# A change to a kernel

A Trainium2 kernel in raw Bass. Each change is traced through the code before it is run; then its result is given, and at the end why.

## The inputs

From the reference program:

~~~python
D_MODEL = 1024
BATCH = 1
SEQ = 1024
DEPTH = 1
DEC_BATCH = 8
DEC_SEQ = 1
PAST_LEN = 4096
PAGE_SIZE = 128
GLA_HEADS = 4
GLA_DK = 64
GLA_DV = 128
GLA_GATE_RANK = 16
GLA_GATE_TEMP = 16.0
GLA_CHUNK = 64
NSA_HEADS = 8
NSA_KV_HEADS = 2
NSA_GROUP = NSA_HEADS // NSA_KV_HEADS
NSA_HEAD_DIM = 64
CMP_LEN = 32
CMP_STRIDE = 16
CMP_HIDDEN = 128
SEL_BLOCK = 64
SEL_TOPK = 16
WINDOW = 512
NSA_QBLK = 64
D_FF = 4 * D_MODEL
EPS = 1e-6
NEG_SCORE = -1e9
FORCE_SCORE = 1e9
GLA_QK_W = GLA_HEADS * GLA_DK
GLA_V_W = GLA_HEADS * GLA_DV
NSA_Q_W = NSA_HEADS * NSA_HEAD_DIM
NSA_KV_W = NSA_KV_HEADS * NSA_HEAD_DIM
MIX_WIDTH = GLA_V_W + NSA_Q_W
IN_SIZES = (GLA_QK_W, GLA_QK_W, GLA_V_W, GLA_V_W, GLA_GATE_RANK, NSA_Q_W, 6 * NSA_KV_W, 3 * NSA_HEADS)
IN_WIDTH = 2 * GLA_QK_W + 2 * GLA_V_W + GLA_GATE_RANK + NSA_Q_W + 6 * NSA_KV_W + 3 * NSA_HEADS
kernel_name = 'hymba_gla_nsa_sandwich_decoder_step'
~~~

The reference program's inputs, by name, type and shape:

~~~text
x_prompt: float32 [1, 1024, 1024]
x_sample: float32 [8, 1, 1024]
cache_nsa_kv: float32 [1, 320, 128, 4, 2, 64]
state_nsa_win: float32 [1, 8, 512, 2, 2, 64]
state_gla: float32 [1, 8, 4, 64, 128]
page_table: int32 [8, 32]
norm_mix_pre: float32 [1, 1024]
norm_mix_post: float32 [1, 1024]
w_in: float32 [1, 1024, 2856]
w_gla_gate: float32 [1, 16, 256]
b_gla_gate: float32 [1, 256]
gla_norm: float32 [1, 128]
w_cmpk_1: float32 [1, 32, 64, 128]
pe_cmpk: float32 [1, 32, 64]
w_cmpk_2: float32 [1, 128, 64]
w_cmpv_1: float32 [1, 32, 64, 128]
pe_cmpv: float32 [1, 32, 64]
w_cmpv_2: float32 [1, 128, 64]
w_out: float32 [1, 1024, 1024]
norm_ffn_pre: float32 [1, 1024]
norm_ffn_post: float32 [1, 1024]
w_ff_up: float32 [1, 1024, 4096]
w_ff_down: float32 [1, 4096, 1024]
~~~

## The kernel

This version passes the check below. Parts that the changes do not touch are left out, as marked.

~~~python
from contextlib import ExitStack
import concourse.bass as bass
from concourse import mybir
FP32 = mybir.dt.float32
INT32 = mybir.dt.int32
ALU = mybir.AluOpType
ACT = mybir.ActivationFunctionType
AX = mybir.AxisListType
ds = bass.ds
D = 1024
T = 1024
B = 8
N = T + B
P = 128
KD = D // P
CH = N // 3
PAST = 4096
PAGE = 128
NPAGES = PAST // PAGE
WIN = 512
GH, DK, DV = 4, 64, 128
CHUNK = 64
H, KVH, HD = 8, 2, 64
G = H // KVH
CLEN, CSTR, CHID = 32, 16, 128
# ... lines 26 to 31 left out
QT = T // P
# ... lines 33 to 36 left out
Z_GQ, Z_GK, Z_GV, Z_GR, Z_Q, Z_KV, Z_SM = 0, 2, 4, 8, 12, 16, 22
NCP = (T - CLEN) // CSTR + 1
NCS = (PAST + 1 - CLEN) // CSTR + 1
NSELS = PAST // SELB + 1
RSEL, RWIN, RCMP = 1024, 640, 119
class Chain:
    def __init__(self, eng, sem):
        self.eng, self.sem, self.base, self.k = eng, sem, 0, 0
    def enter(self, i, per):
        self.start, self.per = self.k, per
        self.base, self.k = i * per + self.k, 0
    def leave(self, rounds):
        assert self.k == self.per, (self.k, self.per)
        self.base, self.k = 0, self.start + rounds * self.per
# ... lines 51 to 61 left out
    M.X = sb("X", [P, QT, D])
    M.hT = sb("hT", [P, KD, N])
    M.Zf = sb("Z", [P, 24 * N])
    M.Z = M.Zf[:, :].rearrange("p (a n) -> p a n", n=N)
    M.ring = sb("ring", [P, 4096])
    M.wt = M.ring[:, :].rearrange("p (s k c) -> p s k c", s=2, c=P)
    M.srow = sb("srow", [P, 4128])
    M.misc = sb("misc", [P, 2560])
    M.Xs = M.misc[0:B, 0:D]
    M.rows = M.srow[:, 0:2 * D].rearrange("p (a d) -> p a d", a=2)
    M.norm_steps = 0
    M.dense = None
    M.ident = sb("ident", [P, P])
    M.ones = sb("ones", [P, P])
    M.nw = sb("nw", [P, 2, KD])
    M.eps = sb("eps", [P, 1])
    M.one = sb("one", [P, 1])
    M.gn = sb("gn", [P, 1])
    M.bg = sb("bg", [P, 2])
    M.wg = sb("wg", [RANK, 256])
    M.gt = sb("gt", [P, QT, NGATE])
    M.sg = sb("sg", [B, 3, B])
    M.zs = sb("zs", [P, 22, B])
    M.pn = sb("pn", [1, 2 * H])
    M.pages = M.Z[:, Z_Q, 0:B * NPAGES].bitcast(INT32)
    M.idx = sb("idx", [P, B * 8], mybir.dt.uint32)
    M.PS = ctx.enter_context(nc.psum_tensor("PS", [P, 8, 512], FP32))
    M.wsm = M.Zf[:, 23 * N:23 * N + KD * (RANK + NGATE)].rearrange("p (k c) -> p k c", k=KD)
    M.mid_steps = 0
    M.sems = {}
    def sem(name):
        if name not in M.sems:
            M.sems[name] = ctx.enter_context(nc.semaphore(name))
        return M.sems[name]
    M.sem = sem
# ... lines 97 to 123 left out
HN = N // 2
# ... lines 125 to 131 left out
    def __init__(self, M, kinds, parts, sums, before=None):
# ... lines 133 to 136 left out
        self.ahead, self.last = (), None
        self.s1, self.s2, self.s4 = (sums[:, i * 512:(i + 1) * 512].rearrange("p (k c) -> p k c", c=P) for i in range(3))
        self.base = dict(prod=0, act=0, dve=0, sums=0, load=[0, 0]) if before is None else before.end()
# ... lines 140 to 228 left out
        self.nc, self.M, self.use, self.front, self.back, self.early = nc, M, use, front, back, early
# ... lines 230 to 235 left out
        self.st = M.Zf[:, 9728:9728 + 4 * (QT + 1)].rearrange("p (a t) -> p a t", a=4)
# ... lines 237 to 263 left out
        nc, M, n, t = self.nc, self.M, self.toks(i), self.order[i]
        last = len(self.M.dense.kinds) - 1
# ... lines 266 to 310 left out
def phase_norms(nc, M, A, O, block, norm):
    NT, dense, use, front, back = QT + 1, M.dense, norm.use, norm.front, norm.back
    toks, junk, diag, st = norm.toks, norm.junk, norm.diag, norm.st
# ... lines 314 to 353 left out
    def _(pe):
        def turn_back(i):
# ... lines 356 to 439 left out
def sample_constants(M):
    K = M.K = Mem()
    at = 760
    def take(n, rows=P):
# ... lines 444 to 447 left out
    K.post, K.biasw, K.cmat = take(512), take(P), take(P)
    K.Qz = take(B * 32).rearrange("p (b x) -> p b x", b=B)
    K.selr, K.cmpb, K.gsum = take(32), take(NCS), take(16, 16)
    K.grow = take(2 * B // 2).rearrange("p (r q) -> p r q", r=2)
    K.gcm, K.slcol, K.rowc, K.winc = take(B // 2, 16), take(1), take(2), take(1)
    K.spare = at
# ... lines 454 to 460 stand in the diff
def gate_pair(M, a):
    return M.hT[:, 2 * a:2 * a + 2, HN:N]
# ... lines 463 to 466 left out
def phase_project(nc, M, A, O):
    NP, HT2, S, G4 = 11, T // 2, M.sem, H // KVH
# ... lines 469 to 479 left out
    K = sample_constants(M)
    M.pe = M.misc[:, 192:224].rearrange("p (v j) -> p v j", v=2)
    M.w2 = M.misc[:, 224:352].rearrange("p (v d) -> p v d", v=2)
    M.slope = M.misc[:, 608:616].rearrange("p (k g) -> p k g", k=KVH)
    M.qsc = M.misc[:, 616:620]
    M.nsl = M.misc[:, 620:628].rearrange("p (g k x) -> p g k x", g=G4, k=KVH)
    M.tri = M.misc[:, 628:756]
    M.eg = M.misc[:, 2400:2416].rearrange("p (b a) -> p b a", a=2)
    M.ends = M.misc[:, 2432:2464].rearrange("p (a c) -> p a c", a=2)
    M.state = Xf[:, 0:2048].rearrange("p (b a v) -> p b a v", b=B, a=2)
    M.w1 = M.ring[:, :].rearrange("p (v j f) -> p v j f", v=2, f=CHID)
# ... lines 491 to 495 left out
    st = M.Zf[:, (Z_Q + 2) * N:(Z_Q + 2) * N + 1536].rearrange("p (s c) -> p s c", s=2)
# ... lines 497 to 500 left out
    neg, soft_r, g_ready = S("gate_negabs"), S("gate_soft"), S("gate_ready")
    consts, scan, dlr, exr, qkr = S("mid_consts"), S("scan_ready"), S("dl_ready"), S("decays_ready"), S("qk_ready")
    turned, rows = S("kv_turned"), [S("kv_rows_act"), S("kv_rows_dve")]
# ... lines 504 to 516 left out
    def cols(t):
# ... lines 518 to 522 left out
    with nc.Block() as block_:
        @block_.sync
        def _(sp):
            def store(t):
# ... lines 527 to 580 left out
        def _(pool):
            def constants():
# ... lines 583 to 588 left out
                pool.wait_ge(consts, 4)
                pool.affine_select(out=M.tri[:, CHUNK:P], in_=M.tri[:, CHUNK:P], compare_op=ALU.is_ge, fill=0.0,
                                   base=-CHUNK, pattern=[[0, CHUNK]], channel_multiplier=1).then_inc(consts, 1)
# ... lines 592 to 599 stand in the diff
                pool.memset(K.gsum, 1.0).then_inc(sconst, 1)
                g4 = K.gsum.rearrange("p (g x) -> p g x", x=G4)
                pool.wait_ge(sconst, 7)
                pool.affine_select(out=g4, in_=g4, compare_op=ALU.is_ge, fill=0.0, base=0,
# ... lines 604 to 607 left out
            def keep_values(t):
# ... lines 609 to 611 left out
                pool.tensor_copy(M.Z[:, Z_KV + 5, cols(t)], st[:, t % 2, 640:768]).then_inc(vcop, 1)
# ... lines 613 to 767 left out
        def _(dve):
# ... lines 769 to 822 left out
            def gated(h):
                dve.wait_ge(sgm, h + 1)
                dve.wait_ge(S("gains_loaded"), 64)
# ... lines 826 to 838 left out
            def sample_consts_2():
                dve.wait_ge(sconst, 9)
                dve.wait_ge(slr, H)
                ch(nc.vector.tensor_tensor(K.t16.rearrange("p (b h) -> p b h", b=2),
                                           K.selr[:, 0:16].rearrange("p (b h) -> p b h", b=2),
                                           M.slope.rearrange("p k g -> p (k g)").rearrange("p (b h) -> p b h", b=1)
                                           .to_broadcast([P, 2, H]), ALU.mult))
                ch(nc.vector.reduce_sum(K.slcol, K.t16, AX.X))
# ... lines 847 to 853 stand in the diff
                ch(nc.vector.tensor_scalar(K.rowc, K.rowc, K.slcol, None, ALU.mult))
                nc.vector.tensor_scalar(K.biasw, K.biasw, K.slcol, None, ALU.mult)
                nc.vector.tensor_scalar(K.cmpb, K.cmpb, K.slcol, None, ALU.mult)
            def page_rows():
                pages = M.Z[:, Z_Q + 1, 0:B * NPAGES]
                ch(nc.vector.tensor_tensor(K.offrow, K.offrow, M.ident[:, :], ALU.mult))
# ... lines 860 to 871 stand in the diff
            nc.vector.tensor_tensor(t2, h22, t1, ALU.subtract).then_inc(hsum, 1)
            dve.wait_ge(hsum, 2)
            nc.vector.tensor_tensor(t3, t2, h11, ALU.subtract).then_inc(hsum, 1)
            nc.vector.tensor_tensor(t4, h21, t2, ALU.subtract).then_inc(hsum, 1)
# ... lines 876 to 918 left out
def phase_mid(nc, M, A, O):
    S, K, G4 = M.sem, M.K, H // KVH
# ... lines 921 to 923 left out
    x2 = Xf[:, 2048:5120].rearrange("p (v h r n) -> p v h r n", v=2, h=3, r=8)
# ... lines 925 to 937 left out
    M.hb = M.misc[:, 604:606]
    M.kcT, M.vcp = M.misc[:, 0:NCP], M.misc[:, 64:64 + P]
    hid = M.misc[:, 352:352 + 4 * NCP].rearrange("p (v h n) -> p v h n", v=2, h=2)
    RS, RW, RC = M.srow[:, 0:RSEL], M.srow[:, RSEL:RSEL + RWIN], M.srow[:, RSEL + RWIN:RSEL + RWIN + RCMP]
    DS, OB, X, VT, KT = 0, 2, 4, 6, 7
# ... lines 943 to 949 left out
    conv, hbr, hidr, kv_r = (S(x) for x in ("cmp_conv", "cmp_bias", "cmp_hid", "cmp_kv"))
    tm, step = S("template_step"), S("mid_step")
    def cols(t):
# ... lines 953 to 955 left out
    with nc.Block() as block:
# ... lines 957 to 964 left out
        def _(pool):
# ... lines 966 to 978 left out
            def templates(i):
                r, pat, base = ((RS, [[1, RSEL]], -(T - P)), (RW, [[1, RWIN]], -WIN), (RC, [[CSTR, RCMP]], CLEN - 1 - (T - P)))[i]
# ... lines 981 to 1014 left out
        def _(pe):
# ... lines 1016 to 1058 left out
            def outputs(t):
# ... lines 1060 to 1078 left out
            def turn_back(t):
# ... lines 1080 to 1197 left out
        def _(dve):
            ch = Chain(dve, step)
            ch.k = M.mid_steps
            def mask(t):
# ... lines 1202 to 1232 left out
            def sums(t):
# ... lines 1234 to 1282 left out
def gather_rows(pool, M, A, ns):
    cache = A["cache_nsa_kv"][0].rearrange("g (m r) w h d -> (g m) (r w h d)", r=4)
# ... lines 1285 to 1290 stand in the diff
    CMP, SEL, WINB = 0, 1, 2
    places = ([(M.Zf, 4096 + i * PW) for i in range(4)] + [(M.X[:, :, :].rearrange("p a n -> p (a n)"), i * PW) for i in range(4)]
              + [(M.Zf, 16512), (M.ring, 0), (M.srow, 2048), (M.ring, 2048)])
# ... lines 1294 to 1296 left out
    NSLOT = 4
    mx = M.misc[:, 640:640 + 12 * NSLOT].rearrange("p (s g k b) -> p s g k b", s=NSLOT, g=2, k=KVH)
    neg = M.misc[:, 688:688 + 6 * NSLOT].rearrange("p (s k b) -> p s k b", s=NSLOT, k=KVH)
# ... lines 1300 to 1302 left out
    SU = [(qt, gp) for qt in order_qt for gp in range(2)]
    NSU = len(SU)
    def shape(n):
        qt, gp = SU[n]
        j0 = max(0, qt - WIN // P)
        return qt, gp, j0, (qt + 1) * P, (qt - j0 + 1) * P
    def chunks(n):
        qt, gp, j0, ls, lw = shape(n)
# ... lines 1311 to 1320 left out
    def pieces(n):
        qt, gp, j0, ls, lw = shape(n)
        return (SEL, SEL0, ls), (WINB, WIN0, lw), (CMP, CMP0, NCP)
    def tiles(n):
        qt, gp, j0, ls, lw = shape(n)
# ... lines 1326 to 1334 left out
    M.all_groups, M.all_units = first_group[NSU], NSU
    base = (0, T, T + RWIN)
# ... lines 1337 to 1341 left out
    turned, pvg, yev = M.sem("p_turned"), M.sem("pv_group"), M.sem("y_moved")
# ... lines 1343 to 1350 left out
    w1s = M.w1s = M.Zf[:, 0:4096].rearrange("p (v h k f) -> p v h k f", v=2, h=2, f=CHID)
    @block.sync
    def _(sp):
# ... lines 1354 to 1356 left out
        for v, name in enumerate(("w_cmpk_1", "w_cmpv_1")):
            rows = A[name][0].rearrange("(h a r) (e l) f -> h a l (r e) f", h=2, a=4, l=32)
# ... lines 1359 to 1364 stand in the diff
        for m in range(2 * NSU):
            n, g = m // 2, m % 2
# ... lines 1367 to 1371 left out
        pool.wait_ge(turned, first_group[NSU - 2])
        gather_rows(pool, M, A, range(3))
    @block.scalar
    def _(act):
        def exps(n, g, k):
# ... lines 1377 to 1392 left out
        def y_out(n):
            qt, gp = SU[n]
# ... lines 1395 to 1424 left out
    def _(dve):
        ch = Chain(dve, step)
        def reduce(n, i):
            qt, gp, j0, ls, lw = shape(n)
# ... lines 1429 to 1434 left out
            for kvh in range(KVH):
                at = 0
# ... lines 1437 to 1452 left out
        def weigh(n, g):
            qt, gp = SU[n]
# ... lines 1455 to 1482 left out
    def _(pe):
        def score(n, i):
            qt, gp, j0, ls, lw = shape(n)
# ... lines 1486 to 1489 left out
            at = 0
# ... lines 1491 to 1514 left out
        def values(n, j):
# ... lines 1516 to 1518 left out
            if j == 0 and n >= 2:
                pe.wait_ge(yev, n - 1)
# ... lines 1521 to 1526 left out
        for n in range(-2, NSU):
# ... lines 1528 to 1535 left out
                        score(n + 2, c)
            for j in pair(n, J - 1):
                values(n, j)
# ... lines 1539 to 1552 stand in the diff
    PT = Zf[:, 22568:23720].rearrange("p (k x) -> p k x", x=P)
    pnT = Zf[0:1, 23720:23784].rearrange("p (w x) -> p w x", w=2)
    vc = Zf[:, 23848:24616].rearrange("p (s n x) -> p s n x", s=3, n=2)
# ... lines 1556 to 1562 left out
    hid = M.srow[:, 3072:3072 + 4 * NCS].rearrange("p (v h n) -> p v h n", v=2, h=2)
    SW = M.misc[:, 0:64].rearrange("p (w x) -> p w x", w=2)
    pcT = M.misc[:, 64:96].rearrange("p (n x) -> p n x", n=2)
    pen = M.misc[0:R, 96:160]
    Sw = [M.misc[:, 352:481], M.misc[:, 606:735]]
# ... lines 1568 to 1594 stand in the diff
        return b // 16 if b >= 0 and b % 16 == 0 and b // 16 < B else None
    def pairs(tau, off):
        b = sequences(tau, off)
# ... lines 1598 to 1602 left out
    def _(pool):
        for n in range(NS, NG * B):
            pool.wait_ge(xt, n - NS + 1)
            pool.wait_ge(vcp, n - NS + 1)
            pool.wait_ge(kt, n - NS + 1)
            gather_rows(pool, M, A, (n,))
        pool.wait_ge(xt, NG * B - 1)
        pool.wait_ge(vcp, NG * B - 1)
        pool.wait_ge(kt, NG * B - 1)
# ... lines 1612 to 1614 left out
    def _(sp):
        sp.wait_ge(S("pv_group"), M.all_groups)
        for b in range(B):
# ... lines 1618 to 1624 left out
            if b % 2 == 0:
# ... lines 1626 to 1628 left out
                  .then_inc(vnl[p % 2], 16)
                sp.dma_start(vn[:, p % 2, 1], O["win_sample"][0, b:b + 2, WIN - 1, 1].rearrange("b h d -> b (h d)"))\
                  .then_inc(vnl[p % 2], 16)
# ... lines 1632 to 1659 stand in the diff
            if n >= 1:
                pe.wait_ge(kte, n)
            for r in range(4):
                last = nc.tensor.transpose(M.PS[:, 2, r * P:(r + 1) * P], raw[:, n % NS, r, 2, :], M.ident[:, :])
            last.then_inc(kt, 1)
        def scores(b, hf):
            pe.wait_ge(kte, NG * b + 4 * hf + 4)
# ... lines 1667 to 1679 left out
        def window_scores(b):
# ... lines 1681 to 1684 left out
                pe.wait_ge(tact, on_act((b - 2) // 2, PCV if b % 2 == 0 else PTV))
            for c in range(4):
                last = nc.tensor.matmul(M.PS[32 * c:32 * c + 32, 6, 0:P], K.Qz[:, b, :], kwT[:, c * P:(c + 1) * P],
# ... lines 1688 to 1694 stand in the diff
            for h in range(2):
                last = nc.tensor.matmul(M.PS[h * HD:(h + 1) * HD, 3, 0:NCS], M.w2[:, 0, :], hid[:, 0, h, :],
                                        start=True, stop=True)
            last.then_inc(kc, 1)
        def compressed_scores(b):
# ... lines 1700 to 1704 left out
            nc.tensor.matmul(M.PS[0:32, 7, 0:NCS], K.Qz[:, b, :], kcT, start=True, stop=True).then_inc(cs, 1)
        def compressed_values(b):
            pe.wait_ge(gel, 4 * b + 4)
# ... lines 1708 to 1714 left out
        def new_scores(p):
# ... lines 1716 to 1720 left out
            last.then_inc(tpe, 1)
        def group_sum(p):
            pe.wait_ge(tdve, on_dve(p, IMR))
# ... lines 1724 to 1732 stand in the diff
            pe.wait_ge(tdve, on_dve(p, PCG))
            pe.wait_ge(wsv, 2 * p + 2)
            for n in range(2):
# ... lines 1736 to 1738 left out
        def turn_maxima(p):
            pe.wait_ge(tdve, on_dve(p, MMR))
            nc.tensor.transpose(M.PS[0:2, 7, 336:464], mm, M.ident[:, :]).then_inc(tpe, 1)
        def turn_back(p):
            pe.wait_ge(tdve, on_dve(p, NRP))
            nc.tensor.matmul(M.PS[:, 7, 496:498], nrep, M.ident[0:2, 0:2], start=True, stop=True).then_inc(tpe, 1)
        def sums(p):
# ... lines 1746 to 1748 left out
            nc.tensor.matmul(M.PS[:, 3, 496:498], K.cmat, lsum, start=True, stop=True).then_inc(tpe, 1)
        def turn_probs(p):
# ... lines 1751 to 1755 left out
        def turn_probs_window(p):
# ... lines 1757 to 1760 left out
        def values(p):
# ... lines 1762 to 1782 left out
        def outputs(p):
# ... lines 1784 to 1792 left out
            last.then_inc(tpe, 1)
        def output_piece(i):
# ... lines 1795 to 1800 stand in the diff
            for c in range(2):
                last = nc.tensor.matmul(M.PS[:, bank_of(M, 0, e) + c, 0:CW], pair_slot(M, 0)[:, KQ * h + k, 0:P],
                                        b[:, k, c * CW:(c + 1) * CW], start=(k == 0), stop=(k == KQ - 1),
                                        skip_group_check=True)
            if k == KQ - 1:
                last.then_inc(X.st.prod, 1)
        pe.wait_ge(S("y_moved"), M.all_units)
        for tau in range(LAST):
# ... lines 1809 to 1826 stand in the diff
    def _(act):
        def copy_values(b, g):
            n = NG * b + g
# ... lines 1830 to 1832 left out
            nc.scalar.activation(vs[b % 3][:, g, :, :], raw[:, n % NS, :, 3, :], ACT.Copy).then_inc(vcp, 1)
        def move_keys(b, g):
            act.wait_ge(kt, NG * b + g + 1)
# ... lines 1836 to 1849 stand in the diff
                act.wait_ge(cs, b)
            nc.scalar.activation(kwT, M.PS[:, 3, :], ACT.Copy).then_inc(kwe, 1)
        def move_compressed_keys(b):
            act.wait_ge(kc, b + 1)
            act.wait_ge(ws, b + 1)
            nc.scalar.activation(kcT, M.PS[:, 3, 0:NCS], ACT.Copy).then_inc(kcv, 1)
        def move_compressed_values(b):
# ... lines 1857 to 1863 left out
        def exp_compressed(p):
            act.wait_ge(tdve, on_dve(p, CMX))
            nc.scalar.activation(pc[:, 0:NCS], pc[:, 0:NCS], ACT.Exp, bias=cneg, accum_out=csum).then_inc(tact, 1)
        def move_compressed_probs(p):
# ... lines 1868 to 1872 left out
        def exps(p):
# ... lines 1874 to 1876 left out
        def move_probs(p):
# ... lines 1878 to 1882 left out
        def move_probs_window(p):
# ... lines 1884 to 1887 left out
        def move_values(p):
            act.wait_ge(tpe, on_pe(p, PV))
            nc.scalar.activation(Osb.rearrange("p b w x -> p (b w x)"), M.PS[:, 7, :], ACT.Copy).then_inc(tact, 1)
        def store(p):
# ... lines 1892 to 1898 left out
        for tau in range(LAST):
            if tau >= 2 and group(tau - 2) is not None:
# ... lines 1901 to 1914 stand in the diff
    def _(dve):
        ch = Chain(dve, step)
# ... lines 1917 to 1933 stand in the diff
                dve.wait_ge(tpe, on_pe(p - 1, PTW))
            nc.vector.scalar_tensor_tensor(out=Ssb[:, hf * 512:(hf + 1) * 512], in0=K.post, scalar=K.slcol,
                                           in1=M.PS[:, 4 + hf, :], op0=ALU.mult, op1=ALU.add).then_inc(sev, 1)
        def move_window_scores(b):
# ... lines 1938 to 1943 left out
            nc.vector.tensor_tensor(Sw[p % 2][:, 0:P], M.PS[:, 6, 0:P], K.biasw if b % 2 == 0 else Sw[p % 2][:, 0:P],
                                    ALU.add).then_inc(wsv, 1)
        def move_compressed_scores(b):
# ... lines 1947 to 1952 left out
            nc.vector.tensor_tensor(pc[:, 0:NCS], M.PS[0:R, 7, 0:NCS], K.cmpb[0:R, :] if b % 2 == 0 else pc[:, 0:NCS],
                                    ALU.add).then_inc(csv, 1)
# ... lines 1955 to 1962 left out
        def max_compressed(p):
# ... lines 1964 to 1966 left out
        def importance(p):
# ... lines 1968 to 1971 left out
            nc.vector.tensor_tensor(imp[:, 1:64], imp[:, 1:64], pc[:, 3:252:4], ALU.add).then_inc(tdve, 1)
        def select(p):
# ... lines 1974 to 1980 left out
            nc.vector.tensor_scalar(pen, imp[:, 0:64], -1.5e9, MASKED, ALU.is_gt, ALU.mult).then_inc(tdve, 1)
            nc.vector.tensor_scalar(pc[:, 0:NCS], pc[:, 0:NCS], K.gcm[:, p:p + 1], None, ALU.mult).then_inc(tdve, 1)
# ... lines 1983 to 1994 stand in the diff
            dve.wait_ge(wsv, 2 * p + 2)
            nc.vector.reduce_max(mm[:, 1:2], Sw[p % 2], AX.X).then_inc(tdve, 1)
        def maxima(p):
# ... lines 1998 to 2002 left out
        def negate(p):
            dve.wait_ge(tpe, on_pe(p, BK))
            nc.vector.tensor_copy(neg, M.PS[:, 7, 496:498]).then_inc(tdve, 1)
        def weights(p):
# ... lines 2007 to 2010 left out
            ch(nc.vector.tensor_tensor(w2c, w2c, K.grow[:, :, p], ALU.mult))
            nc.vector.tensor_scalar(SW[:, 0, :], K.selr, w2c[:, 0:1], None, ALU.mult)
            nc.vector.tensor_scalar(SW[:, 1, :], K.selr, w2c[:, 1:2], None, ALU.mult).then_inc(tdve, 1)
# ... lines 2014 to 2034 stand in the diff
        dve.wait_ge(tact, on_act(NPAIR - 1, YV))
        mix_sums(nc, dve, M, slice(HN - B, HN))
def mix_views(M):
    X = M.mix = Mem()
    X.st = M.dense = Seven(M, ["first"] * (KD // 2), [3] * (KD // 2), M.Zf[:, 8192:9728], M.dense)
    X.st.ahead, X.st.last = (M1, M2), KD // 2 - 1
    X.hsum = M.sem("mix_summed")
    X.h11, X.h12, X.h21, X.h22 = (M.hT[:, h * KQ:(h + 1) * KQ, t * HN:(t + 1) * HN] for h in range(2) for t in range(2))
    X.t1, X.t2, X.t3, X.t4 = X.h12, *(M.Zf[:, i * KQ * HN:(i + 1) * KQ * HN].rearrange("p (k n) -> p k n", n=HN)
                                      for i in range(3))
    return X
def mix_loads(sp, M, A):
    load_x(sp, M, A)
    sp.dma_start(M.rows[:, 0, :], A["norm_mix_post"].to_broadcast([P, D])).then_inc(M.sem("rows_loaded"), 16)
def mix_weights(sp, M, A, n):
    st, w, c = M.mix.st, pair_slot(M, n), slice(2 * n * P, 2 * (n + 1) * P)
# ... lines 2051 to 2053 left out
    for q in range(KVH):
        sp.dma_start(w[q * HD:(q + 1) * HD, KQ:KD, :], nsa[q, :, :, c]).then_inc(st.ready[n % 2], 16)
def mix_sums(nc, dve, M, c):
    X = M.mix
# ... lines 2058 to 2062 left out
def phase_mix_out(nc, M, A, block_, norm):
    NP = KD // 2
    X = M.mix
    st, hsum = X.st, X.hsum
# ... lines 2067 to 2105 left out
def phase_ffn(nc, M, A, O, block_, norm):
    NP = 32
    kinds = [("up", "first" if g == 0 else "add")[n % 8 // 4] for g in range(4) for n in range(8)]
    st = M.dense = Seven(M, kinds, [2] * NP, M.Zf[:, 14448:15984], M.dense)
    st.last = NP - 1
# ... lines 2111 to 2223 left out
    M = Mem()
# ... lines 2225 to 2240 left out
def kernel(**inputs):
# ... lines 2242 to 2245 left out
    arrays, A, O = {}, {}, {}
    for name, x in inputs.items():
        x = np.ascontiguousarray(x)
        arrays[f"in_{name}"] = x
        A[name] = nc.dram_tensor(f"in_{name}", x.shape, mybir.dt.from_np(x.dtype), kind="ExternalInput").ap()
    for name, shape in OUTS:
        O[name] = nc.dram_tensor(f"out_{name}", shape, FP32, kind="ExternalOutput").ap()
# ... lines 2253 to 2255 left out
~~~

## The check

Each version is built for the chip and then run in the instruction-level simulator with its race detector on. The run must end, and the outputs must be finite and agree with the reference within bounds. A version can fail by a data race, a semaphore race, a deadlock, NaN or inf, wrong values, a read of memory that it has not written, or a refusal by the build. The simulator fills memory that was never written with NaN and refuses most reads of bytes that still belong to an earlier tile.

## Change 1, to the kernel above

~~~diff
--- before.py
+++ after.py
@@ -454,7 +454,7 @@
     scratch = M.X[:, 7, 7728 - 7 * D:7972 - 7 * D]
     K.offrow, K.xrow, K.pcol, K.t16 = scratch[:, 0:128], scratch[:, 128:160], scratch[:, 160:161], scratch[:, 161:177]
     K.pm, K.c32, K.off, K.ptf = scratch[:, 177:178], scratch[:, 178:179], scratch[:, 179:180], scratch[:, 180:244]
-    K.which = M.X[:, 7, 7972 - 7 * D:7976 - 7 * D]
+    K.which = M.X[:, 7, 7972 - 7 * D:7980 - 7 * D]
     return K
 def gate_seg(M, a, h, n=HN):
     return M.hT[:, 2 * a + h, HN:HN + n]
@@ -592,8 +592,8 @@
             def sample_numbers():
                 for h in range(H):
                     pool.memset(M.slope[:, h // G4, h % G4:h % G4 + 1], 2.0 ** (-8.0 * (h + 1) / H)).then_inc(slr, 1)
-                for r, pat, base, cm in ((K.post, [[1, 4], [4, 4], [16, 32]], 0, 0), (K.biasw, [[1, P]], 0, 0),
-                                         (K.cmpb, [[CSTR, NCS]], CLEN - 1 - PAST, 0), (K.offrow, [[1, 4], [0, 4], [4, 8]], 0, 0),
+                for r, pat, base, cm in ((K.post, [[1, 4], [4, 4], [32, 32]], 0, 0), (K.biasw, [[1, P]], 0, 0),
+                                         (K.cmpb, [[CSTR, NCS]], CLEN - 1 - PAST, 0), (K.offrow, [[1, 4], [0, 8], [8, 4]], 0, 0),
                                          (K.xrow, [[1, 32]], 0, 0), (K.pcol, [[0, 1]], 0, 1)):
                     pool.iota(r, pattern=pat, base=base, channel_multiplier=cm,
                               allow_small_or_imprecise_dtypes=True).then_inc(sconst, 1)
@@ -847,7 +847,7 @@
                 ch(nc.vector.tensor_tensor(K.xrow, K.xrow, K.selr, ALU.mult))
                 ch(nc.vector.reduce_sum(K.pm, K.xrow, AX.X))
                 ch(nc.vector.tensor_tensor(K.c32, K.pcol, K.pm, ALU.subtract))
-                for out_, m, a in ((K.rowc[:, 0:1], 16.0, -float(PAST)), (K.rowc[:, 1:2], 16.0, float(2048 - PAST)),
+                for out_, m, a in ((K.rowc[:, 0:1], 32.0, -float(PAST)), (K.rowc[:, 1:2], 32.0, float(CSTR - PAST)),
                                    (K.winc, 4.0, -float(WIN))):
                     ch(nc.vector.tensor_scalar(out_, K.c32, m, a, ALU.mult, ALU.add))
                 ch(nc.vector.tensor_scalar(K.biasw, K.biasw, K.winc, None, ALU.add))
@@ -860,12 +860,15 @@
                 ch(nc.vector.reduce_sum(K.off, K.offrow, AX.X))
                 dve.wait_ge(S("pages_loaded"), 16)
                 ch(nc.vector.tensor_copy(pages, M.pages))
-                ch(nc.vector.reduce_sum(K.which, K.selr.rearrange("p (j x) -> p j x", j=4), AX.X))
-                ch(nc.vector.tensor_scalar(K.ptf, pages[:, 0::4], K.which[:, 0:1], None, ALU.mult))
-                for j in range(1, 4):
-                    ch(nc.vector.scalar_tensor_tensor(out=K.ptf, in0=pages[:, j::4], scalar=K.which[:, j:j + 1], in1=K.ptf,
+                ch(nc.vector.reduce_sum(K.which, K.selr.rearrange("p (j x) -> p j x", j=8), AX.X))
+                pg = pages.rearrange("p (b c j) -> p b c j", c=4, j=8)
+                even, odd = (K.ptf.rearrange("p (b f c) -> p b f c", f=2, c=4)[:, :, f, :] for f in range(2))
+                ch(nc.vector.tensor_scalar(even, pg[:, :, :, 0], K.which[:, 0:1], None, ALU.mult))
+                for j in range(1, 8):
+                    ch(nc.vector.scalar_tensor_tensor(out=even, in0=pg[:, :, :, j], scalar=K.which[:, j:j + 1], in1=even,
                                                       op0=ALU.mult, op1=ALU.add))
-                ch(nc.vector.tensor_scalar(K.ptf, K.ptf, float(PAGE // 4), K.off, ALU.mult, ALU.add))
+                ch(nc.vector.tensor_scalar(even, even, float(PAGE // 4), K.off, ALU.mult, ALU.add))
+                ch(nc.vector.tensor_scalar(odd, even, float(CSTR // 4), None, ALU.add))
                 nc.vector.tensor_copy(M.idx[:, :], K.ptf)
             nc.vector.tensor_tensor(t1, h12, h11, ALU.subtract).then_inc(hsum, 1)
             dve.wait_ge(hsum, 1)
@@ -1285,6 +1288,8 @@
     for n in ns:
         pool.indirect_dma_start(M.Zf[:, 4096 + n % 3 * 2048:4096 + (n % 3 + 1) * 2048], None, cache,
                                 bass.IndirectOffsetOnAxis(M.idx[:, n:n + 1], 0)).then_inc(M.sem(f"gathered{n % 3}"), 16)
+def kept_rows(O):
+    return O["y_prompt"][0].rearrange("(p a) d -> p a d", a=KD)
 def phase_attend(nc, M, A, O, block):
     PW = T + RWIN + 64
     SEL0, WIN0, CMP0 = 0, T, T + RWIN
@@ -1359,6 +1364,14 @@
             for h in range(2):
                 for a in range(4):
                     sp.dma_start(w1s[32 * a:32 * a + 32, v, h, :, :], rows[h, a]).then_inc(M.sem("sample_w1"), 16)
+        kept = kept_rows(O)
+        sp.dma_start(kept[:, 0:4, :], M.hT[:, 0:4, 0:T]).then_inc(M.sem("rows_kept"), 16)
+        for n in range(NSU):
+            qt, gp = SU[n]
+            if gp == 0:
+                sp.wait_ge(yev, n + 1)
+                sp.dma_start(kept[:, 4:6, qt * P:(qt + 1) * P], M.hT[:, 4:6, qt * P:(qt + 1) * P])\
+                  .then_inc(M.sem("rows_kept"), 16)
         sp.wait_ge(moved_rows, 16)
     @block.gpsimd
     def _(pool):
@@ -1539,14 +1552,18 @@
 def phase_sample(nc, M, A, O, block):
     K, S = M.K, M.sem
     NG, NS, NPAIR, R = 8, 3, B // 2, 16
-    SEG = (127, 128)
+    EVENS, NODD = 128, NCS // 2
     Zf, Xf = M.Zf, M.X[:, :, :].rearrange("p a n -> p (a n)")
     w1s = M.w1s
     raw = Zf[:, 4096:10240].rearrange("p (s r w x) -> p s r w x", s=NS, r=4, w=4)
-    xf = [Zf[:, 10240:10240 + 32 * 128], Zf[:, 14336:14336 + 32 * 129]]
+    xf = [Zf[:, 10240:14336], Zf[:, 14336:18432]]
     x2 = [x.rearrange("p (r w h e n) -> p r w h e n", r=4, w=2, h=2, e=2) for x in xf]
     x2b = [x.rearrange("p (r k n) -> p r k n", r=4, k=8) for x in xf]
-    x2e = [x.rearrange("p (k n) -> p k n", k=32) for x in xf]
+    both = M.hT[:, 0:4, 0:T]
+    both_b = both.rearrange("p r (k n) -> p r k n", k=8)
+    both_c = both.rearrange("p r (w h e n) -> p r w h e n", w=2, h=2, e=2)
+    wab = [M.hT[:, 4 + v, 0:T].rearrange("p (k f) -> p k f", f=CHID) for v in range(2)]
+    hid_half = lambda v, par: M.srow[:, 3072:3072 + 4 * NCS].rearrange("p (v h n) -> p v h n", v=2, h=2)[:, v, :, par::2]
     ksT = Zf[:, 18464:20512].rearrange("p (c n) -> p c n", c=4)
     vn = Zf[0:1, 20512:21536].rearrange("p (s w b x) -> p s w b x", s=2, b=2, w=2)
     Ssb = Zf[:, 21536:22561]
@@ -1568,27 +1585,37 @@
     pc = M.misc[0:R, K.spare:K.spare + 256]
     imp = M.misc[0:R, K.spare + 256:K.spare + 256 + NSELS]
     st = M.misc[:, K.spare + 322:2560]
-    mm, neg, lsum, w2c, pen16 = st[:, 4:6], st[:, 6:8], st[:, 8:10], st[:, 10:12], st[:, 12:28]
+    mm, neg, lsum, w2c, pen32 = st[:, 4:6], st[:, 6:8], st[:, 8:10], st[:, 10:12], st[:, 72:104]
     cmax, cneg, csum, crec, top, Mx = st[0:R, 28:29], st[0:R, 29:30], st[0:R, 30:31], st[0:R, 31:32], st[0:R, 32:40], st[0:2, 40:72]
     win = A["state_nsa_win"][0].rearrange("b (c p) w h d -> b w p c (h d)", p=P)
     ld = [S(f"gathered{i}") for i in range(NS)]
-    xt, vcp, kt, kte, edge = S("blocks_turned"), S("v_copied"), S("k_turned"), S("k_moved"), S("edge_copied")
+    xt, vcp, kt, kte, summed = S("blocks_turned"), S("v_copied"), S("k_turned"), S("k_moved"), S("blocks_summed")
     sc, sev, conv, gel = S("slc_scores"), S("slc_scores_moved"), S("conv_done"), S("gelu_done")
     kc, kcv, cs, csv, vcd, vcv = S("kc_done"), S("kc_moved"), S("cmp_scores"), S("cmp_scores_moved"), S("vc_done"), S("vc_moved")
     wkl, wvl, vnl = S("win_k_loaded"), [S(f"win_v_loaded{i}") for i in range(3)], [S(f"new_v_loaded{i}") for i in range(2)]
     kwt, kwe, ws, wsv = S("kw_turned"), S("kw_moved"), S("win_scores"), S("win_scores_moved")
     tpe, tact, tdve, step = S("tail_on_tensor"), S("tail_on_scalar"), S("tail_on_vector"), S("sample_step")
+    cmb, first, wsum, kept = S("products_combined"), S("first_products_moved"), S("tap_weights_summed"), S("rows_kept")
+    back = [S(f"rows_back{i}") for i in range(2)]
+    VV, UV, WV = (1, 2), (3, 5), (4, 6)
     SN, GS, PD, PCT, MT, BK, LM, PTT, PTW, PV, YT = range(1, 12)
     CEX, PCV, EX, PTV, PWV, OV, YV = range(1, 8)
     SNV, CMX, IMR, PENR, PCG, MMR, NRP, NGR, WR = range(1, 10)
+    def on_conv(b, what):
+        return 6 * b + what
+    def on_cmb(b, v, what):
+        return 6 * b + 3 * v + what
     def on_pe(p, what):
         return 11 * p + what
     def on_act(p, what):
         return 7 * p + what
     def on_dve(p, what):
         return 9 * p + what
-    LAST = 16 * (B - 1) + 40
-    CONV = 9
+    def product(kind, v):
+        at = {VV: v * 256, UV: 512, WV: 768}[kind]
+        return M.PS[:, at // 512, at % 512:at % 512 + 256].rearrange("p (h n) -> p h n", h=2)
+    LAST = 16 * (B - 1) + 41
+    CONV, OUT = 11, 4
     X = mix_views(M)
     def sequences(tau, off):
         b = tau - off
@@ -1632,28 +1659,44 @@
         sp.wait_ge(tpe, on_pe(2, PV))
         for n in range(2):
             mix_weights(sp, M, A, n)
+        sp.wait_ge(conv, on_conv(B, 0))
+        rows = kept_rows(O)
+        for i, c in enumerate((slice(0, HN), slice(HN, T))):
+            sp.dma_start(M.hT[:, 4:6, c], rows[:, 4:6, c]).then_inc(back[i], 16)
+            sp.dma_start(M.hT[:, 0:4, c], rows[:, 0:4, c]).then_inc(back[i], 16)
         sp.wait_ge(tact, on_act(NPAIR - 1, YV))
         mix_loads(sp, M, A)
     @block.tensor
     def _(pe):
         def conv_piece(b, i):
-            seg, v, piece = i // 8, i // 4 % 2, i % 4
-            n = 4 * b + 2 * seg + v
-            if piece == 0:
-                pe.wait_ge(xt, NG * b + 4 + 4 * seg)
-                if seg == 1:
-                    pe.wait_ge(edge, b + 1)
-                if n >= 2:
-                    pe.wait_ge(gel, n - 1)
-            if b == 0 and i == 0:
-                pe.wait_ge(S("sample_w1"), 256)
-            out = M.PS[:, n % 2, 0:2 * SEG[seg]].rearrange("p (h n) -> p h n", h=2)
-            for j in range(4 * piece, 4 * piece + 4):
-                half, r, e = j // 8, j // 2 % 4, j % 2
-                last = nc.tensor.matmul(out, w1s[:, v, half, 2 * r + e, :], x2[seg][:, r, v, :, e, half:half + SEG[seg]],
-                                        start=(j == 0), stop=(j == 15))
-            if piece == 3:
-                last.then_inc(conv, 1)
+            for m in range(3 * i, 3 * i + 3):
+                what, j = ((VV, 0), (VV, 1), (UV, 0), (WV, 0), (UV, 1), (WV, 1))[m // 8], m % 8
+                kind, v = what
+                if j == 0:
+                    if kind is VV:
+                        if v == 0:
+                            pe.wait_ge(xt, NG * b + 4)
+                        if b >= 1:
+                            pe.wait_ge(first, 2 * b - 1 + v)
+                    elif kind is UV:
+                        if v == 0:
+                            pe.wait_ge(xt, NG * b + 8)
+                        if v == 1 or b >= 1:
+                            pe.wait_ge(cmb, on_cmb(b - 1 + v, 1 - v, 2))
+                    else:
+                        if v == 0:
+                            pe.wait_ge(summed, 4 * b + 4)
+                            pe.wait_ge(wsum, 2)
+                        if v == 1 or b >= 1:
+                            pe.wait_ge(cmb, on_cmb(b - 1 + v, 1 - v, 3))
+                    if b == 0 and m == 0:
+                        pe.wait_ge(S("sample_w1"), 256)
+                r, e = j // 2, j % 2
+                w = {VV: w1s[:, v, 1, j, :], UV: w1s[:, v, 0, j, :], WV: wab[v][:, j, :]}[kind]
+                x = {VV: x2[0][:, r, v, :, e, :], UV: x2[1][:, r, v, :, e, :], WV: both_c[:, r, v, :, e, :]}[kind]
+                last = nc.tensor.matmul(product(kind, v), w, x, start=(j == 0), stop=(j == 7))
+                if j == 7:
+                    last.then_inc(conv, 1)
         def turn(b, g):
             n = NG * b + g
             pe.wait_ge(ld[n % NS], 16 * (n // NS + 1))
@@ -1688,7 +1731,7 @@
                                         start=True, stop=True)
             last.then_inc(ws, 1)
         def compressed_keys(b):
-            pe.wait_ge(gel, 4 * b + 3)
+            pe.wait_ge(gel, 4 * b + 2)
             pe.wait_ge(kwe, b + 1)
             if b >= 2:
                 pe.wait_ge(tact, on_act(b // 2 - 1, YV))
@@ -1724,9 +1767,8 @@
             nc.tensor.matmul(M.PS[0:R, 7, 256:320], K.gsum, imp[:, 0:64], start=True, stop=True).then_inc(tpe, 1)
         def spread_mask(p):
             pe.wait_ge(tdve, on_dve(p, PENR))
-            p4 = pen.rearrange("p (f c k) -> p f c k", f=2, c=4)
             for c in range(4):
-                last = nc.tensor.matmul(M.PS[32 * c:32 * c + 32, 7, 320:336], M.ident[0:R, 0:32], p4[:, :, c, :],
+                last = nc.tensor.matmul(M.PS[32 * c:32 * c + 32, 7, 320:336], M.ident[0:R, 0:32], pen[:, 16 * c:16 * c + 16],
                                         start=True, stop=True)
             last.then_inc(tpe, 1)
         def turn_compressed(p):
@@ -1795,6 +1837,7 @@
             e, h, b = (M1, 0, X.h11) if i < 4 else (M2, 1, X.h21)
             if i == 0:
                 X.st.wait_loaded(pe, 0)
+                pe.wait_ge(back[0], 32)
                 pe.wait_ge(gel, 4 * B)
                 pe.wait_ge(sev, B)
             k = i % 4
@@ -1809,18 +1852,18 @@
             b, i = divmod(tau - CONV, 16)
             if 0 <= b < B:
                 conv_piece(b, i)
-            if 0 <= tau - CONV - 16 * B < 8:
-                output_piece(tau - CONV - 16 * B)
+            if 0 <= tau - CONV - 16 * B - OUT < 8:
+                output_piece(tau - CONV - 16 * B - OUT)
             if group(tau) is not None:
                 turn(*group(tau))
             for off, what in ((8, lambda b: scores(b, 0)), (16, lambda b: scores(b, 1)), (13, window_keys),
-                              (15, window_scores), (22, compressed_keys), (23, compressed_scores),
-                              (26, compressed_values)):
+                              (15, window_scores), (23, compressed_keys), (24, compressed_scores),
+                              (28, compressed_values)):
                 if sequences(tau, off) is not None:
                     what(sequences(tau, off))
-            for off, what in ((10, new_scores), (25, group_sum), (27, spread_mask), (28, turn_compressed),
-                              (28, turn_maxima), (29, turn_back), (30, sums), (32, turn_probs), (33, turn_probs_window),
-                              (34, values), (37, outputs)):
+            for off, what in ((10, new_scores), (26, group_sum), (28, spread_mask), (29, turn_compressed),
+                              (29, turn_maxima), (30, turn_back), (31, sums), (33, turn_probs), (34, turn_probs_window),
+                              (35, values), (38, outputs)):
                 if pairs(tau, off) is not None:
                     what(pairs(tau, off))
     @block.scalar
@@ -1836,14 +1879,17 @@
             if 2 * b + g // 4 >= 1:
                 act.wait_ge(sc, 2 * b + g // 4)
             nc.scalar.activation(ksT[:, g % 4, :], M.PS[:, 2, :], ACT.Copy).then_inc(kte, 1)
-        def gelu(b, seg, v):
-            n = 4 * b + 2 * seg + v
-            act.wait_ge(conv, n + 1)
-            if seg == 0 and b >= 1:
+        def move_first(b, v):
+            act.wait_ge(conv, on_conv(b, VV[v]))
+            if b >= 1:
                 act.wait_ge((kc, vcd)[v], b)
-            out = hid[:, v, :, 0:SEG[0]] if seg == 0 else hid[:, v, :, SEG[0]:NCS]
-            nc.scalar.activation(out, M.PS[:, n % 2, 0:2 * SEG[seg]].rearrange("p (h n) -> p h n", h=2),
-                                 ACT.Gelu_apprx_tanh, bias=M.hb[:, v:v + 1]).then_inc(gel, 1)
+            w = product(VV, v)
+            nc.scalar.activation(hid_half(v, 1), w[:, :, 1:EVENS], ACT.Copy)
+            nc.scalar.activation(hid_half(v, 0), w, ACT.Copy).then_inc(first, 1)
+        def gelu(b, v, par):
+            act.wait_ge(cmb, on_cmb(b, v, 3 if par == 0 else 1))
+            nc.scalar.activation(hid_half(v, par), hid_half(v, par), ACT.Gelu_apprx_tanh, bias=M.hb[:, v:v + 1])\
+              .then_inc(gel, 1)
         def move_window_keys(b):
             act.wait_ge(kwt, b + 1)
             if b >= 1:
@@ -1901,14 +1947,17 @@
                 copy_values(*group(tau - 2))
             if group(tau) is not None:
                 move_keys(*group(tau))
-            b, i = divmod(tau - CONV, 16)
-            if i % 4 == 3 and 0 <= b < B:
-                gelu(b, i // 8, i // 4 % 2)
-            for off, what in ((13, move_window_keys), (22, move_compressed_keys), (26, move_compressed_values)):
+            for off, v, par in ((19, 0, 1), (22, 0, 0), (25, 1, 1), (27, 1, 0)):
+                if sequences(tau, off) is not None:
+                    gelu(sequences(tau, off), v, par)
+            for off, v in ((14, 0), (17, 1)):
+                if sequences(tau, off) is not None:
+                    move_first(sequences(tau, off), v)
+            for off, what in ((13, move_window_keys), (23, move_compressed_keys), (28, move_compressed_values)):
                 if sequences(tau, off) is not None:
                     what(sequences(tau, off))
-            for off, what in ((23, exp_compressed), (28, move_compressed_probs), (29, exps), (32, move_probs),
-                              (33, move_probs_window), (35, move_values), (37, store)):
+            for off, what in ((24, exp_compressed), (29, move_compressed_probs), (30, exps), (33, move_probs),
+                              (34, move_probs_window), (36, move_values), (38, store)):
                 if pairs(tau, off) is not None:
                     what(pairs(tau, off))
     @block.vector
@@ -1917,17 +1966,36 @@
         def turn_blocks(b, g):
             n = NG * b + g
             dve.wait_ge(ld[n % NS], 16 * (n // NS + 1))
-            seg = g // 4
+            seg, c = g // 4, 32 * (g % 4)
             if b >= 1:
-                dve.wait_ge(conv, 4 * (b - 1) + 2 + 2 * seg)
-            c = 32 * (g % 4) + seg
+                dve.wait_ge(conv, on_conv(b - 1, (VV, UV)[seg][1]))
+                dve.wait_ge(summed, 4 * b)
             nc.vector.transpose(x2b[seg][:, :, :, c:c + 32],
                                 raw[:, n % NS, :, 0:2, :].rearrange("p r w (k x) -> p r (w k) x", x=32)).then_inc(xt, 1)
-        def copy_edge(b):
+        def sum_blocks(b, c):
             if b >= 1:
-                dve.wait_ge(conv, 4 * b)
-            dve.wait_ge(xt, NG * b + 4)
-            nc.vector.tensor_copy(x2e[1][:, :, 0:1], x2e[0][:, :, 127:128]).then_inc(edge, 1)
+                dve.wait_ge(conv, on_conv(b - 1, WV[1]))
+            if b == 0 and c == 0:
+                dve.wait_ge(kept, 16 * (1 + M.all_units // 2))
+            dve.wait_ge(xt, NG * b + 5 + c)
+            cols = slice(32 * c, 32 * c + 32)
+            nc.vector.tensor_tensor(both_b[:, :, :, cols], x2b[0][:, :, :, cols], x2b[1][:, :, :, cols], ALU.add)\
+              .then_inc(summed, 1)
+        def sum_taps():
+            dve.wait_ge(S("sample_w1"), 256)
+            dve.wait_ge(kept, 16 * (1 + M.all_units // 2))
+            for v in range(2):
+                nc.vector.tensor_tensor(wab[v], w1s[:, v, 0, :, :], w1s[:, v, 1, :, :], ALU.add).then_inc(wsum, 1)
+        def odd_outputs(b, v):
+            dve.wait_ge(conv, on_conv(b, UV[v]))
+            dve.wait_ge(first, 2 * b + v + 1)
+            u = product(UV, v)
+            nc.vector.tensor_tensor(hid_half(v, 1), u[:, :, 0:NODD], hid_half(v, 1), ALU.add).then_inc(cmb, 1)
+            nc.vector.tensor_tensor(hid_half(v, 0), u, hid_half(v, 0), ALU.add).then_inc(cmb, 1)
+        def even_outputs(b, v):
+            dve.wait_ge(conv, on_conv(b, WV[v]))
+            dve.wait_ge(cmb, on_cmb(b, v, 2))
+            nc.vector.tensor_tensor(hid_half(v, 0), product(WV, v), hid_half(v, 0), ALU.subtract).then_inc(cmb, 1)
         def move_scores(p, hf):
             dve.wait_ge(sc, 4 * p + 3 + hf)
             if p >= 1:
@@ -1983,12 +2051,12 @@
         def mask(p):
             dve.wait_ge(tpe, on_pe(p, PD))
             dve.wait_ge(sev, 2 * p + 2)
-            ch(nc.vector.tensor_tensor(pen16.rearrange("p (f k) -> p f k", f=2),
-                                       M.PS[:, 7, 320:336].rearrange("p (f k) -> p f k", f=2),
-                                       K.rowc.rearrange("p (f k) -> p f k", k=1).to_broadcast([P, 2, 8]), ALU.add))
+            ch(nc.vector.tensor_tensor(pen32.rearrange("p (f k) -> p f k", f=2),
+                                       M.PS[:, 7, 320:336].rearrange("p (f k) -> p f k", f=1).to_broadcast([P, 2, 16]),
+                                       K.rowc.rearrange("p (f k) -> p f k", k=1).to_broadcast([P, 2, 16]), ALU.add))
             for f in range(2):
-                v = Ssb[:, f * 512:(f + 1) * 512].rearrange("p (a k i) -> p a k i", a=16, k=8)
-                m = pen16[:, 8 * f:8 * f + 8].rearrange("p (a k i) -> p a k i", a=1, i=1).to_broadcast([P, 16, 8, 4])
+                v = Ssb[:, f * 512:(f + 1) * 512].rearrange("p (a k i) -> p a k i", a=16, k=16)
+                m = pen32[:, 16 * f:16 * f + 16].rearrange("p (a k i) -> p a k i", a=1, i=1).to_broadcast([P, 16, 16, 2])
                 last = nc.vector.tensor_tensor(v, v, m, ALU.add)
             ch(last)
             nc.vector.reduce_max(mm[:, 0:1], Ssb, AX.X)
@@ -2014,21 +2082,29 @@
         dve.wait_ge(S("pv_group"), M.all_groups)
         nc.vector.memset(pc[:, NCS:256], 0.0)
         for tau in range(LAST):
-            if sequences(tau, 8) is not None:
-                copy_edge(sequences(tau, 8))
+            if tau == 8:
+                sum_taps()
             if group(tau) is not None:
                 turn_blocks(*group(tau))
-            for off, what in ((15, move_window_scores), (23, move_compressed_scores)):
+            for off, c in ((12, 0), (13, 1), (14, 2), (16, 3)):
+                if sequences(tau, off) is not None:
+                    sum_blocks(sequences(tau, off), c)
+            for off, what, v in ((19, odd_outputs, 0), (22, even_outputs, 0), (25, odd_outputs, 1), (27, even_outputs, 1)):
+                if sequences(tau, off) is not None:
+                    what(sequences(tau, off), v)
+            for off, what in ((15, move_window_scores), (24, move_compressed_scores)):
                 if sequences(tau, off) is not None:
                     what(sequences(tau, off))
             for off, what in ((9, lambda p: move_scores(p, 0)), (17, lambda p: move_scores(p, 1)), (10, move_new_scores),
-                              (23, max_compressed), (24, importance), (25, select), (27, mask), (28, maxima),
-                              (29, negate), (30, weights)):
+                              (24, max_compressed), (25, importance), (26, select), (28, mask), (29, maxima),
+                              (30, negate), (31, weights)):
                 if pairs(tau, off) is not None:
                     what(pairs(tau, off))
+        for i in range(2):
+            dve.wait_ge(back[i], 32)
         nc.vector.tensor_tensor(X.t1, X.h12, X.h11, ALU.subtract).then_inc(X.hsum, 1)
         dve.wait_ge(X.hsum, 1)
-        dve.wait_ge(conv, 4 * B)
+        dve.wait_ge(conv, on_conv(B, 0))
         dve.wait_ge(kt, NG * B)
         dve.wait_ge(vcp, NG * B)
         mix_sums(nc, dve, M, slice(0, HN - B))
~~~

### Trace

**Step 1. The hunks in order.**
- `K.which`: 4 columns become 8.
- `sample_numbers`: new iota patterns for `K.post`, `K.offrow`.
- `rowc`: factor 32, second base `CSTR - PAST`.
- `page_rows`: eight pages per selection, `even`/`odd` halves of `K.ptf`.
- `kept_rows`, SP in `phase_attend`: parts of `hT` stored into `O["y_prompt"]`, semaphore `rows_kept`.
- `phase_sample` views: `xf` 4096 each, `both`, `wab` over `hT`, `hid_half`, `pen32` at `st[:, 72:104]`.
- Semaphores `summed`, `cmb`, `first`, `wsum`, `kept`, `back`; `product` in PSUM banks 0 and 1.
- SP reload into `hT`; PE `conv_piece` rewritten; waits in `compressed_keys`, `spread_mask`, `output_piece`.
- ACT `move_first`, `gelu`; DVE `turn_blocks`, `sum_blocks`, `sum_taps`, `odd_outputs`, `even_outputs`, `mask`; schedule offsets.

**Step 2. Gather order.** The new `offrow` is p//32 + 8*(p%4), with (p//4)%8 the page. A row holds four tokens, so even groups carry tokens 32k+4a+r, and `odd` adds `float(CSTR // 4)`, four rows or 16 tokens. Eight pages make 1024 tokens per `c`, which gives `rowc` = 32*c32 - 4096, plus 16 for the odd half. `K.post` steps 32 per column. The `ptf` view (b f c) gives column 8b+4f+c, which is the group number. The `which` sum over x=4 needs 8 columns, 804 to 811 of row 7, inside 1024. Each write of `even` goes through `ch` before the next read. The arithmetic agrees.

**Step 3. Mask.** `pen[:, 16*c:16*c+16]` goes to quadrant c: 16 blocks of 64 tokens per 1024 tokens. Column n of 32 belongs to block n//2, matching `k=16`, i=2. `take` places `spare` near 2103 if it starts at 760 and packs closely, so `st` is about 135 wide and 104 fits. Whether another name uses `st[:, 72:104]` stands in left-out lines.

**Step 4. Kept rows.** QT=8 gives NSU=16 and eight units with gp 0. There are 1+8 DMAs, 144 increments, and DVE waits for `16 * (1 + M.all_units // 2)` = 144. Only the full total is awaited, so partial counts mislead nobody. Each store of rows 4:6 follows `sp.wait_ge(yev, n + 1)`. The reload waits for all 48 products, `on_conv(B, 0)`; `back[0]` and `back[1]` each reach 32. DVE waits for both before `X.t1`, and PE waits for `back[0]` before using h11. What orders the write of `hT[:, 0:4]` before the first store is in left-out lines.

**Step 5. Is the three-product algebra right?** V = B·E, U = A·O, W = (A+B)(E+O). Odd outputs are U[0:127] + V[1:128]; even ones are W - (U+V) = A·E + B·O. `move_first` writes 127 and 128 columns, `odd_outputs` adds U to both, and `even_outputs` subtracts the held sum from W. NCS=255 splits 128/127. The values hold.

**Step 6. Counters.** The `conv` order is VV0 1, VV1 2, UV0 3, WV0 4, UV1 5, WV1 6, matching `VV, UV, WV`. `cmb` goes 1,2 (odd v0), 3, then 4,5, 6, and `gelu` fires at offsets 19, 22, 25, 27, so `gel` 4b+2 covers keys and 4b+4 values. For b=1, VV0 waits `first` ≥ 1 and VV1 waits ≥ 2. The byte-level reuse of each 256-column product is therefore covered.

**Step 7. PSUM banks.** `product` puts VV0 in bank 0, columns 0:256, and VV1 in bank 0, columns 256:512. UV is bank 1, 0:256; WV is bank 1, 256:512. Groups run one after another on PE, so a later `start` clears no bits of an unfinished sum. Accumulation is intact.

What about a reader of one half while PE writes the other? At b=0:
- VV0 is m=0..7, ending in piece i=2, tau 13. `conv` becomes 1.
- ACT `move_first(0, 0)` waits only for `conv` ≥ 1 and reads bank 0, columns 0:256, all 128 partitions.
- VV1 is m=8..15, tau 13 to 16. Its guard is `if b >= 1:`, so for b=0 nothing is awaited.

PE can thus write columns 256:512 of bank 0 while ACT reads columns 0:256 of the same bank. For b=3, VV1 waits `first` ≥ 6, which is `move_first(2, 1)`, not `move_first(3, 0)`. For b=7 the threshold is 14, again without (7,0). No trip orders the pair.

Bank 1 repeats it. UV0 of b=0 ends at m=23. DVE `odd_outputs(0, 0)` waits `conv` ≥ 3 and `first` ≥ 1, then reads bank 1, 0:256. WV0 starts at m=24 in bank 1 after `summed` ≥ 4 and `wsum` ≥ 2, neither of which follows `odd_outputs`. By tau they meet: DVE at offset 19, PE at 19 to 21.

The Trainium skill's PSUM page says that two engines on one bank and quadrant collide even on disjoint columns, that the hardware does not arbitrate, and that guarding must be by bank and quadrant. The removed code alternated `n % 2` whole banks, so its next product was written in the other bank.

**Step 8. DVE order at the sequence change.** `turn_blocks(b, 0)` waits `summed` ≥ 4b. The fourth increment for b-1 is `sum_blocks(b-1, 3)` at offset 16, tau = 16b, and in the loop it stands after `turn_blocks`. If `group(tau)` gives (b, 0) at tau = 16b, DVE blocks on its own later instruction at tau 16. If the group falls at 16b+1, `sum_blocks` comes first. `group` is left out, so this remains a possible hang, later than the first bank-0 overlap.

**Step 9. Remaining accesses.** `both` is first written after `kept` reaches 144; `wab` likewise, after `sample_w1` 256. The DVE additions take at most one PSUM input each, which is legal. `move_first` has its increment on the second activation; ScalarE is stated as strict FIFO, and that increment follows the first copy in the queue.

**Step 10. Weighing.** Addressing, algebra and semaphore totals agree. The printed lines leave PE writes and ACT or DVE reads of banks 0 and 1 unordered in every sequence, beginning with VV1 against `move_first(0, 0)`. The hang of step 8 depends on an unseen line and is met afterwards. The forecast is a PSUM bank conflict reported as a data race.

Verdict before the run: it fails with a data race (chance of passing: 21 in 100).

### Result

The version failed with a data race.

~~~text
PsumBankConflict: PSUM bank conflict (core 0): Activation READ(PS) and the earlier PE WRITE(PS) both use PSUM bank 0, partitions 0-31, and nothing orders them: the earlier instruction is PE instruction #2368 and engine Activation is only synchronized with PE instructions through #2362.
Prior Instruction I-6490 :  PE Matmult out=[dt.float32@PS_set+256:[[4096, 128], [1, 256]]] in=[dt.float32@Z_set+13824:[[24768, 128], [256, 2], [1, 128]], dt.float32@Z_set+3840:[[24768, 128], [1, 128]]] start_tensor_calc=False stop_tensor_calc=False tile_size=(128, 128) tile_position=(0, 0) 
Current Instruction I-8116 : ACT Activation wait:S[conv_done]>=1 out=[dt.float32@srow_set+3073:[[4128, 128], [255, 2], [2, 127]]] in=[dt.float32@PS_set+1:[[4096, 128], [128, 2], [1, 127]], 0, 1, 0] func=ActivationFunctionType.Copy 
~~~

## Trying a fix

Step 7 found this fault: PE #2368, at column 256, is `VV` v=1, j=6; the `conv_done` >= 1 reader is `move_first(0, 0)`. Both use bank 0. Alternating banks, each write awaiting its bank's last reader, mends bank 1's `UV`/`WV` pair too.

~~~diff
--- before.py
+++ after.py
@@ -1613,6 +1613,6 @@
         return 9 * p + what
     def product(kind, v):
-        at = {VV: v * 256, UV: 512, WV: 768}[kind]
-        return M.PS[:, at // 512, at % 512:at % 512 + 256].rearrange("p (h n) -> p h n", h=2)
+        bank = {VV: v, UV: 0, WV: 1}[kind]
+        return M.PS[:, bank, 0:256].rearrange("p (h n) -> p h n", h=2)
     LAST = 16 * (B - 1) + 41
     CONV, OUT = 11, 4
@@ -1678,16 +1678,20 @@
                             pe.wait_ge(xt, NG * b + 4)
                         if b >= 1:
-                            pe.wait_ge(first, 2 * b - 1 + v)
+                            pe.wait_ge(cmb, on_cmb(b - 1, 1, 2 + v))
                     elif kind is UV:
                         if v == 0:
                             pe.wait_ge(xt, NG * b + 8)
-                        if v == 1 or b >= 1:
-                            pe.wait_ge(cmb, on_cmb(b - 1 + v, 1 - v, 2))
+                        if v == 0:
+                            pe.wait_ge(first, 2 * b + 1)
+                        else:
+                            pe.wait_ge(cmb, on_cmb(b, 0, 2))
                     else:
                         if v == 0:
                             pe.wait_ge(summed, 4 * b + 4)
                             pe.wait_ge(wsum, 2)
-                        if v == 1 or b >= 1:
-                            pe.wait_ge(cmb, on_cmb(b - 1 + v, 1 - v, 3))
+                        if v == 0:
+                            pe.wait_ge(first, 2 * b + 2)
+                        else:
+                            pe.wait_ge(cmb, on_cmb(b, 0, 3))
                     if b == 0 and m == 0:
                         pe.wait_ge(S("sample_w1"), 256)
~~~

Products alternate between banks 0 and 1, and each start waits for the reader two products back. Writers start at offsets 16, 19, 21, 24, 27 and 29; their readers stand at 14, 17, 19, 22, 25 and 27, so no wait points forward in the schedule. The final output already waits for every `gelu`. The remaining risk is a fault hidden behind the first one, such as the possible hang of step 8 or a conflict in the shifted tail. Chance of passing: 77 in 100.

The patched version passed the check.

The pass confirms the cure for bank 0: PE now writes a bank only after its earlier reader. No run tested the bank 1 lines alone, and the patched version was not run on a chip. "each start waits" is false for the first trip: `if b >= 1:` leaves `VV` 0 and 1 without that wait, harmlessly. The patch gives up slack: `UV` 0 and `WV` 0 now need `first` from their own trip.

## Why change 1 failed

The rule is the one the Trainium skill's PSUM page gives: guard PSUM by bank and 32-partition quadrant, because TensorE and ScalarE must not use one of them at the same time even at disjoint columns. Before the change, `n % 2` put successive products in different banks, and `pe.wait_ge(gel, n - 1)` held each product from the third on until the `gelu` of the one two before it had finished reading.

On the chip harm comes where the accesses overlap in time: the page reports `PSUM_COLLISION`, status 1004 and wrong data for readers.

The trace in hindsight. The forecast was right, and step 7 decided it.

Step 1 is wrong in one item of its list: in `spread_mask` no wait changes, only the operand, from `p4[:, :, c, :]` to `pen[:, 16 * c:16 * c + 16]`; nothing later rests on it.

The second fault of step 7, in bank 1, is not in the patched version: UV moves to bank 0, and WV0 waits for `first` ≥ 2b+2.

Step 8's possible hang rested on the left-out `group`; the patched version keeps those DVE lines and ran to its end, so the hang does not occur. That pass also settles step 3's doubt about `st[:, 72:104]` and step 4's about the write of `hT[:, 0:4]`, both of which rested on left-out lines, as far as the check reaches.

To carry over. When a change packs two matmul products into halves of one PSUM bank, check by bank and quadrant, not by columns, that the write of the second product and the ScalarE or VectorE reader of the first are ordered, the first trip included: the write waits for the reader, as here, or the reader waits for both products.
